# AdaLN pooling and attention layers with experts, then convolution and attention blocks

A Trainium2 kernel in Tile, and a series of changes to it. Each change is traced through the code, then its result is given.

The kernel keeps two activations, `x` (512 columns) and `xc` (256 columns), resident in SBUF. It runs a windowed pooling layer and an attention layer, each followed by a routed expert stage, and then convolution and attention blocks on `x`. The modulation vectors `mod[0]` and `mod[1]` are built four columns at a time by `adaln_block` or its halves `adaln_mm` and `adaln_end`, whose calls are spread among other work so that weight loads overlap it. Matmuls accumulate in eight PSUM banks from `psp`; `S`, `V` and `G` do the elementwise work on rotating SBUF tiles such as `t2p`, `s8p`, `hip` and `lop`. The framework records which instruction writes and reads each tile and inserts the semaphore waits, and a tile takes its slot at its first write.

## The inputs

The reference program's inputs, by name, type and shape:

~~~text
x: float32 [1, 512, 1024]
c: float32 [1, 1024]
ctx: float32 [1, 256, 1024]
c_ctx: float32 [1024]
w_mod: float32 [2, 1024, 6144]
b_mod: float32 [2, 6144]
norm1_g: float32 [2, 1024]
norm2_g: float32 [2, 1024]
pool_w: float32 [1, 4, 256, 256]
pool_b: float32 [1, 4, 256]
pool_ls: float32 [1, 1024]
attn_wqkv: float32 [1, 1024, 1536]
attn_qg: float32 [1, 64]
attn_kg: float32 [1, 64]
attn_wo: float32 [1, 1024, 1024]
sgu_win: float32 [0, 1024, 2048]
sgu_bin: float32 [0, 2048]
sgu_lng: float32 [0, 1024]
sgu_lnb: float32 [0, 1024]
sgu_ws: float32 [0, 8, 128, 128]
sgu_bs: float32 [0, 8, 128]
sgu_wout: float32 [0, 1024, 1024]
moe_wrg: float32 [2, 1024, 4]
moe_brg: float32 [2, 4]
moe_wre: float32 [2, 1024, 16]
moe_bre: float32 [2, 16]
moe_wg: float32 [2, 16, 1024, 256]
moe_wu: float32 [2, 16, 1024, 256]
moe_wd: float32 [2, 16, 256, 1024]
positions_2: int32 [1, 512]
rel_bias_2: float32 [32, 24]
norm_gains_2: float32 [2, 4, 1024]
sb_w_qkv_2: float32 [1, 1024, 3072]
sb_w_o_2: float32 [1, 1024, 1024]
dil_w_qkv_2: float32 [1, 1024, 4608]
dil_w_o_2: float32 [1, 512, 1024]
mla_w_in_2: float32 [0, 1024, 672]
mla_q_norm_2: float32 [0, 384]
mla_w_qb_2: float32 [0, 384, 1536]
mla_kv_norm_2: float32 [0, 256]
mla_w_kvb_2: float32 [0, 256, 2048]
mla_w_o_2: float32 [0, 1024, 1024]
ffn_w_up_2: float32 [2, 1024, 5632]
ffn_conv_w_2: float32 [2, 3, 5632]
ffn_conv_b_2: float32 [2, 5632]
ffn_w_down_2: float32 [2, 2816, 1024]
~~~

## The kernel

This version passes the check below. Parts that the changes do not touch are left out, as marked.

~~~python
import math
import numpy as np
import concourse.bass as bass
import concourse.mybir as mybir
from concourse.masks import make_identity
F32 = mybir.dt.float32
F32R = mybir.dt.float32r
F16 = mybir.dt.float16
BF16 = mybir.dt.bfloat16
I32 = mybir.dt.int32
AF = mybir.ActivationFunctionType
ALU = mybir.AluOpType
AX = mybir.AxisListType
ds = bass.ds
D = 1024
NCH = 8
T = 512
TC = 256
EPS = 1e-6
NEG = -1e30
NEXP = 16
FF = 2816
NFF = 22
_VEC = {}
# ... lines 25 to 31 left out
NVEC = _nv
def _ff_chunk(b, j):
    return (0 if j < 2 else NFF) + 2 * b + (j % 2)
class K:
    pass
def build(tc, A, out, stop=None, dbg=None):
    nc = tc.nc
    V, S, G, PE = nc.vector, nc.scalar, nc.gpsimd, nc.tensor
    import contextlib
    es = contextlib.ExitStack()
    const = es.enter_context(tc.tile_pool(name="const", bufs=1))
    pers = es.enter_context(tc.tile_pool(name="pers", bufs=1))
    rawp = es.enter_context(tc.tile_pool(name="raw", bufs=3))
    hip = es.enter_context(tc.tile_pool(name="whi", bufs=4))
    lop = es.enter_context(tc.tile_pool(name="wlo", bufs=4))
    t2p = es.enter_context(tc.tile_pool(name="t2", bufs=10))
    s8p = es.enter_context(tc.tile_pool(name="s8", bufs=10))
    smp = es.enter_context(tc.tile_pool(name="sm", bufs=1))
    psp = es.enter_context(tc.tile_pool(name="ps", bufs=8, space=bass.MemoryType.PSUM))
    drp = es.enter_context(tc.tile_pool(name="dr", bufs=1, space=bass.MemoryType.DRAM))
    ph = K()
    class phase:
        def __init__(self, **n):
            self.n = n
        def __enter__(self):
            self.es = contextlib.ExitStack()
            for name, n in self.n.items():
                setattr(ph, name, self.es.enter_context(tc.tile_pool(name=nm(name), bufs=n)))
        def __exit__(self, *e):
            self.es.close()
            for name in self.n:
                setattr(ph, name, None)
    uid = [0]
    def nm(p):
        uid[0] += 1
        return f"{p}{uid[0]}"
    def PS(dt=F32):
        return psp.tile([128, 512], dt, tag="ps", name=nm("ps"))
    def s8(dt=F32):
        return s8p.tile([128, 2048], dt, tag="s8", name=nm("s8"))
# ... lines 72 to 78 left out
    def t2(dt=F32, n=512):
        return t2p.tile([128, 516], dt, tag="t2", name=nm("t2"))[:, 0:n]
    def s8r():
        return s8(F32R)
    def tv(shape, dt=F32):
        n = math.prod(shape)
        t = t2p.tile([128, 516 if dt == F32 else 1032], dt, tag="t2", name=nm("tv"))[:, 0:n]
        ax = "abcd"[: len(shape)]
        return t.rearrange(f"p ({' '.join(ax)}) -> p {' '.join(ax)}", **dict(zip(ax, shape)))
    def t2r():
        return t2p.tile([128, 516], F32R, tag="t2", name=nm("t2r"))[:, 0:512]
    def sm(shape, dt=F32, tag=None):
        n = nm("sm")
        return smp.tile(shape, dt, tag=tag or n, name=n)
    def gsm(shape, dt=F32, tag=None):
        n = nm("g")
        return ph.g.tile(shape, dt, tag=tag or n, name=n)
    mm = PE.matmul
    ident = const.tile([128, 128], F32, name="ident")
    make_identity(nc, ident)
    vec = const.tile([128, NVEC], F32, name="vec")
    S.dma_start(vec, A["vec"])
    zero1 = const.tile([128, 1], F32, name="zero1")
    V.memset(zero1, 0.0)
    ones = const.tile([128, 1], F32, name="ones")
    V.memset(ones, 1.0)
    ones128 = const.tile([128, 128], F32, name="ones128")
    V.memset(ones128, 1.0)
    def vc(name, i=0, n=1):
        o = _VEC[name] + i
        return vec[:, o : o + n]
    def dump(name, ap):
        if dbg is not None and name in dbg:
            nc.sync.dma_start(dbg[name], ap)
    x = pers.tile([128, NCH, T], F32, name="x")
    xc = pers.tile([128, NCH, TC], F32, name="xc")
    for h in range(2):
        nc.sync.dma_start(x[:, 4 * h : 4 * h + 4, :], A["xT"][:, 4 * h : 4 * h + 4, :])
    def transpose(dst, src, idt=None):
        PE.transpose(dst, src, ident if idt is None else idt)
    epst = const.tile([128, 1], F32, name="epst")
    V.memset(epst, EPS)
    def rstd_from(ss, scale, shape, tag, o=None):
        wide_ = shape[1] > 32
        def tmp(sfx):
            return t2(n=shape[1]) if wide_ else sm(shape, tag=tag + sfx)
        r = tmp("_r")
        S.activation(r, ss, AF.Sqrt, scale=scale, bias=epst)
        y = tmp("_y")
        V.reciprocal(y, r)
        q = tmp("_q")
        V.scalar_tensor_tensor(q, y, -0.5, y, op0=ALU.mult, op1=ALU.mult)
        V.tensor_scalar(r, ss, scale, EPS, op0=ALU.mult, op1=ALU.add)
        V.tensor_tensor(q, q, r, op=ALU.mult)
        if o is None:
            o = sm(shape, tag=tag + "_o")
        V.scalar_tensor_tensor(o, q, 1.5, y, op0=ALU.add, op1=ALU.mult)
        return o
    def bcast(r, n):
        ps = PS()
        for b in range(n // 128):
            transpose(ps[:, b * 128 : b * 128 + 128], r[:, b : b + 1].to_broadcast([128, 128]))
        return ps
    class SumSq:
        def __init__(self, n, engs=(V, G)):
            self.n, self.engs, self.acc, self.k = n, engs, {}, 0
        def add(self, ap):
            i = self.k % len(self.engs)
            self.k += 1
            if i not in self.acc:
                self.acc[i] = t2()
                S.activation(self.acc[i][:, : self.n], ap, AF.Square)
            else:
                q = t2()
                S.activation(q[:, : self.n], ap, AF.Square)
                self.engs[i].tensor_tensor(self.acc[i][:, : self.n], self.acc[i][:, : self.n], q[:, : self.n], op=ALU.add)
        def compact(self, tag):
            nb, na = self.n // 128, len(self.acc)
            ps = PS()
            for b in range(nb):
                for i in range(na):
                    mm(ps[:, b : b + 1], self.acc[i][:, b * 128 : b * 128 + 128], ones, start=(i == 0), stop=(i == na - 1))
            return rstd_from(ps[:, :nb], 1.0 / D, [128, nb], tag)
    nsplit = [0]
    def split_w(raw, n=1024):
        hi = hip.tile([128, 1024], F32R, tag="hi", name=nm("hi"))
        lo = lop.tile([128, 1024], F32R, tag="lo", name=nm("lo"))
        S.copy(hi[:, :n], raw)
        eng = G if nsplit[0] % 4 == 3 else V
        nsplit[0] += 1
        eng.tensor_tensor(lo[:, :n], raw, hi[:, :n], op=ALU.subtract)
        return hi, lo
    nraw = [0]
    ring = []
    def load_raw(src, n=2048):
        slots = [rawp] * 3
        if getattr(ph, "rawx", None) is not None:
            slots.append(ph.rawx)
        slots += ring
        pool = slots[nraw[0] % len(slots)]
        nraw[0] += 1
        raw = pool if pool in ring else pool.tile([128, 2048], F32, tag="raw", name=nm("raw"))
# ... lines 181 to 183 left out
    def mm3(ps, ahi, alo, bhi, blo, start, stop):
        mm(ps, ahi, bhi, start=start, stop=False)
        mm(ps, ahi, blo, start=False, stop=False)
        mm(ps, alo, bhi, start=False, stop=stop)
    cs = const.tile([128, NCH, 32], F32, name="cs")
    V.memset(cs, 0.0)
    S.activation(cs[:, :, 0], vc("c", 0, 8), AF.Silu)
    S.activation(cs[:, :, 1], vc("c_ctx", 0, 8), AF.Silu)
    mod = [pers.tile([128, 48, 2], F32, name=f"mod{l}") for l in range(2)]
    def adaln_block(l, nb):
        adaln_mm(l, nb)
        adaln_end(l, nb)
    adps = {}
    def adaln_mm(l, nb):
        ps = adps[l, nb] = PS()
        for u in range(2):
            raw = load_raw(A["wmod"][l, nb, :, 2048 * u : 2048 * u + 2048])
            for kk in range(4):
                mm(ps[32 * kk : 32 * kk + 32, :], cs[:, 4 * u + kk, :], raw[:, 512 * kk : 512 * kk + 512],
                   start=(u == 0), stop=(u == 1), tile_position=(0, 32 * kk))
    def adaln_end(l, nb):
        ev = t2()
        S.copy(ev, adps.pop((l, nb)))
        pt = PS()
        for b in range(4):
            transpose(pt[:, b * 128 : b * 128 + 128], ev[:, b * 128 : b * 128 + 128])
        m = mod[l][:, 4 * nb : 4 * nb + 4, :]
        V.reduce_sum(m, pt.rearrange("p (b g r) -> p b r g", g=4, r=32)[:, :, 0:2, :], axis=AX.X)
        V.tensor_tensor(m, m, vc("b_mod", 48 * l + 4 * nb, 4).rearrange("p (b o) -> p b o", o=1).to_broadcast([128, 4, 2]),
                        op=ALU.add)
    def gain_mod(l, normname, chunk, r, tag):
        a = sm([128, 8], tag=tag)
        V.scalar_tensor_tensor(a, mod[l][:, 8 * chunk : 8 * chunk + 8, r], 1.0, vc(normname, 8 * l, 8),
                               op0=ALU.add, op1=ALU.mult)
        return a
    def shift(l, chunk, r):
        return mod[l][:, 8 * chunk : 8 * chunk + 8, r]
    phs = contextlib.ExitStack()
    phs.enter_context(phase(rawx=1, g=1))
    ring.extend(s8() for _ in range(4))
    rows = [(x, T, 0), (xc, TC, 1)]
    corr = const.tile([128, 4, 16], F32, name="corr")
    S.dma_start(corr, A["corr"])
    S.dma_start(xc, A["ctxT"])
    poolw = s8()
    S.dma_start(poolw, A["poolw"])
    npw = [0]
    def wide():
        npw[0] += 1
        if npw[0] % 2:
            return hip.tile([128, 1024], F32, tag="hi", name=nm("pw"))
        return lop.tile([128, 1024], F32, tag="lo", name=nm("pw"))
    def stats(r):
        xr, n, _ = rows[r]
        ss = SumSq(n)
        for c in range(NCH):
            ss.add(xr[:, c, :])
        return ss
    def half_cols(r, h):
        a = sm([128, 4], tag=f"a1_{r}{h}")
        V.scalar_tensor_tensor(a, mod[0][:, 8 + 4 * h : 12 + 4 * h, r], 1.0, vc("norm1_g", 4 * h, 4),
                               op0=ALU.add, op1=ALU.mult)
        return a
    def half_gate(r, h):
        g_ = sm([128, 4], tag=f"gl{r}{h}")
        V.tensor_tensor(g_, mod[0][:, 16 + 4 * h : 20 + 4 * h, r], vc("pool_ls", 4 * h, 4), op=ALU.mult)
        b_ = sm([128, 4], tag=f"glb{r}{h}")
        V.tensor_tensor(b_, g_, vc("pool_b", 4 * h, 4), op=ALU.mult)
        return g_, b_
    rb, a1, gl, pooled = {}, {}, {}, {}
    ssq = [SumSq(T), SumSq(TC)]
    hps = {}
    def pool_pre(r, g):
        xr, n, _ = rows[r]
        hps[r, g] = []
        for k in range(2):
            c = 2 * g + k
            hp = wide()
            V.memset(hp[:, 0:8], 0.0)
            V.memset(hp[:, 8 + n : 16 + n], 0.0)
            tmp = t2()
            V.scalar_tensor_tensor(tmp[:, :n], xr[:, c, :], a1[r, c // 4][:, c % 4 : c % 4 + 1], rb[r][:, :n],
                                   op0=ALU.mult, op1=ALU.mult)
            S.activation(hp[:, 8 : 8 + n], tmp[:, :n], AF.Identity, bias=shift(0, 0, r)[:, c : c + 1])
            hps[r, g].append(hp)
    def pool_win(r, g):
        xr, n, _ = rows[r]
        w = 2 << g
        ps_p = []
        E = G if r else V
        for k in range(2):
            hp = hps[r, g][k]
            cur = hp
            lo_, hi_ = 0, n + 16
            for stp in range(g + 1):
                nx = wide()
                if stp == 0:
                    lo_ += 1
                    E.tensor_tensor(nx[:, lo_:hi_], cur[:, lo_ - 1 : hi_ - 1], cur[:, lo_:hi_], op=ALU.add)
                else:
                    dlt = 1 << (stp - 1)
                    lo_ += dlt
                    hi_ -= dlt
                    E.tensor_tensor(nx[:, lo_:hi_], cur[:, lo_ - dlt : hi_ - dlt], cur[:, lo_ + dlt : hi_ + dlt],
                                    op=ALU.add)
                cur = nx
            E.tensor_tensor(cur[:, 8:16], cur[:, 8:16], corr[:, g, 0:8], op=ALU.mult)
            E.tensor_tensor(cur[:, n : n + 8], cur[:, n : n + 8], corr[:, g, 8:16], op=ALU.mult)
            p = t2()
            V.scalar_tensor_tensor(p[:, :n], cur[:, 8 : 8 + n], 1.0 / w, hp[:, 8 : 8 + n],
                                   op0=ALU.mult, op1=ALU.subtract)
            ps_p.append(p)
        pooled[r, g] = ps_p
    def pool_back(r, g):
        xr, n, _ = rows[r]
        ps_p = pooled.pop((r, g))
        g_, b_ = gl[r, g // 2]
        for f in range(2):
            c = 2 * g + f
            ps = PS()
            for k in range(2):
                mm(ps[:, :n], poolw[:, (2 * g + k) * 256 + f * 128 : (2 * g + k) * 256 + f * 128 + 128],
                   ps_p[k][:, :n], start=(k == 0), stop=(k == 1))
            ev = t2()
            S.activation(ev[:, :n], ps[:, :n], AF.Identity, scale=g_[:, c % 4 : c % 4 + 1], bias=b_[:, c % 4 : c % 4 + 1])
            G.tensor_tensor(xr[:, c, :], xr[:, c, :], ev[:, :n], op=ALU.add)
    def pool_sq(r, g):
        for f in range(2):
            ssq[r].add(rows[r][0][:, 2 * g + f, :])
    rowi = const.tile([128, 128], F32, name="rowi")
    coli = const.tile([128, 1], F32, name="coli")
    rowi_i = t2p.tile([128, 516], I32, tag="t2", name="rowi_i")[:, 0:128]
    coli_i = t2p.tile([128, 516], I32, tag="t2", name="coli_i")[:, 0:1]
# ... lines 317 to 320 left out
    tri = const.tile([128, 128], BF16, name="tri")
    V.tensor_scalar(tri, rowi, coli, None, op0=ALU.is_gt)
    onesb = const.tile([128, 128], BF16, name="onesb")
    V.memset(onesb, 1.0)
    pri = const.tile([128, 4], F32, name="pri")
    V.tensor_scalar(pri, rowi[:, 0:4], -1.0, 4.0, op0=ALU.mult, op1=ALU.add)
    ebase = {}
    for cap in (128, 96):
        ebase[cap] = const.tile([128, 32], F32, name=f"ebase{cap}")
        V.tensor_scalar(ebase[cap], rowi[:, 0:32], float(cap), None, op0=ALU.mult)
    rbias = const.tile([128, 2, 20], F32, name="rbias")
    S.dma_start(rbias, A["rbias"].rearrange("(o l) e -> o l e", o=1).to_broadcast([128, 2, 20]))
    def bc(ap, shape):
        return ap.to_broadcast(shape)
    def moe_start(l, segs, cap):
        st = K()
        st.l, st.cap = l, cap
        st.segs, st.ntb = [], 0
        for xr, n, r in segs:
            q = K()
            q.xr, q.n, q.r, q.nb, q.tb0, q.psl = xr, n, r, n // 128, st.ntb, None
            st.ntb += q.nb
            st.segs.append(q)
        st.h2d = drp.tile([st.ntb * 128, D], F32, name=f"h2d{l}")
        st.ytok = drp.tile([2 * st.ntb * 128 + 128, D], F32, name=f"ytok{l}")
        st.LG = gsm([128, st.ntb, 20], tag="LG")
        st.wr = gsm([128, NCH, 32], tag="wr")
        S.dma_start(st.wr, A["wr"][:, l])
        st.trs = []
        return st
    def hch(q, c):
        per = 2048 // q.n
        return q.hts[c // per][:, (c % per) * q.n : (c % per) * q.n + q.n]
    def moe_chunk(st, i, c):
        q = st.segs[i]
        if q.psl is None:
            q.psl = PS()
            q.hts = [s8() for _ in range(NCH * q.n // 2048)]
            q.a2 = gain_mod(st.l, "norm2_g", 4, q.r, f"a2_{q.r}")
        S.activation(hch(q, c), q.xr[:, c, :], AF.Copy, scale=q.a2[:, c : c + 1])
        k = c % 4
        mm(q.psl[32 * k : 32 * k + 32, : q.n], st.wr[:, c, :], hch(q, c), start=(c < 4), stop=(c >= 4),
           tile_position=(0, 32 * k))
    def moe_shift(st, i):
        q = st.segs[i]
        b2 = shift(st.l, 3, q.r)
        pc = PS()
        for c in range(NCH):
            mm(pc[:, 0:20], b2[:, c : c + 1].to_broadcast([128, 128]), st.wr[:, c, 0:20],
               start=(c == 0), stop=(c == NCH - 1))
        q.cst = gsm([128, 1, 20], tag=f"cst{i}")
        V.tensor_tensor(q.cst[:, 0, :], pc[:, 0:20], rbias[:, st.l, :], op=ALU.add)
        q.b2r = half("b2")
        for h_ in range(2):
            pt = PS()
            for c in range(4):
                transpose(pt[:, c * 128 : c * 128 + 128], b2[:, 4 * h_ + c : 4 * h_ + c + 1].to_broadcast([128, 128]))
            S.copy(q.b2r[:, 512 * h_ : 512 * h_ + 512], pt)
    def moe_close(st, i, ss):
        q = st.segs[i]
        n, nb = q.n, q.nb
        ev = t2()
        S.copy(ev[:, :n], q.psl[:, :n])
        q.rs = ss.compact(f"n2_{q.r}")
        pt = PS()
        for b in range(nb):
            transpose(pt[:, b * 128 : b * 128 + 128], ev[:, b * 128 : b * 128 + 128])
        lg = st.LG[:, q.tb0 : q.tb0 + nb, :]
        V.reduce_sum(lg, pt[:, :n].rearrange("p (b q m) -> p b m q", q=4, m=32)[:, :, 0:20, :], axis=AX.X)
        V.tensor_tensor(lg, lg, bc(q.rs.rearrange("p (b o) -> p b o", o=1), [128, nb, 20]), op=ALU.mult)
        V.tensor_tensor(lg, lg, bc(q.cst, [128, nb, 20]), op=ALU.add)
        def tr(b):
            ht = half("ht")
            for h_ in range(2):
                pt = PS()
                for c in range(4):
                    transpose(pt[:, c * 128 : c * 128 + 128], hch(q, 4 * h_ + c)[:, b * 128 : b * 128 + 128])
                S.activation(ht[:, 512 * h_ : 512 * h_ + 512], pt, AF.Copy, scale=q.rs[:, b : b + 1])
            G.tensor_tensor(ht, ht, q.b2r, op=ALU.add)
            G.dma_start(st.h2d[(q.tb0 + b) * 128 : (q.tb0 + b) * 128 + 128, :], ht)
        st.trs += [lambda b=b: tr(b) for b in range(nb)]
    def moe_tr(st, n):
        for _ in range(min(n, len(st.trs))):
            st.trs.pop(0)()
    def moe_run(st, side={}, chunk=None, done=None):
        l, segs, cap, ntb, LG, h2d, ytok = st.l, st.segs, st.cap, st.ntb, st.LG, st.h2d, st.ytok
        NT = ntb * 128
        nov = (2 * NT) // cap
        nblk = NEXP + nov
        N = ntb
        eb = ebase[cap]
        moe_tr(st, 2)
        gl_ = LG[:, :, 0:4]
        el_ = LG[:, :, 4:20]
# ... lines 415 to 434 left out
        M = gsm([128, 2, N, 16], tag="M")
        for j, o_ in enumerate((oh1, oh2)):
            V.tensor_tensor(M[:, j].rearrange("p n (g i) -> p n g i", g=4),
                            bc(goh.rearrange("p n (g o) -> p n g o", o=1), [128, N, 4, 4]),
# ... lines 439 to 442 left out
        pos_ps = psn[:, 0 : N * 16].rearrange("p (n e) -> p n e", e=16)
        mm(psn[:, 0 : N * 16], tri, Mb.rearrange("p n e -> p (n e)"), start=True, stop=(N == 1))
        for b in range(N - 1):
            for b2_ in range(b + 1, N):
                mm(pos_ps[:, b2_, :], onesb, Mb[:, b, :], start=False, stop=(b == N - 2 and b2_ == N - 1))
        pcn = PS()
        for b in range(N):
            mm(pcn[:, 0:16], onesb, Mb[:, b, :], start=(b == 0), stop=(b == N - 1))
        moe_tr(st, 2)
        J = -(-NT // cap) - 1
# ... lines 453 to 490 left out
        for j in range(2):
            ohr = t2p.tile([128, 1032], F16, tag="t2", name=nm("ohr"))[:, 0 : N * 128].rearrange("p (n r) -> p n r", r=128)
# ... lines 493 to 529 left out
        def gather_rows(dst, col):
            G.indirect_dma_start(out=dst, out_offset=None, in_=h2d[:, :],
                                 in_offset=bass.IndirectOffsetOnAxis(ap=col, axis=0))
        def scatter_rows(col, src):
            G.indirect_dma_start(out=ytok[:, :], out_offset=bass.IndirectOffsetOnAxis(ap=col, axis=0),
                                 in_=src, in_offset=None)
        xg, xs_, pgs, hid, wgu = {}, {}, {}, {}, {}
        def gather(e):
            xg[e] = half("xg")
            gather_rows(xg[e][0:cap, :], idx[0:cap, e : e + 1])
# ... lines 540 to 552 left out
        def weights(e):
            for u in range(2):
                raw = load_raw(A["mgu"][l, e, :, 2048 * u : 2048 * u + 2048])
                wgu[e, u] = [split_w(raw[:, 1024 * s_ : 1024 * s_ + 1024]) for s_ in range(2)]
# ... lines 557 to 605 left out
        for e in range(NEXP + 1):
# ... lines 607 to 610 left out
            if e < NEXP:
                if e > 0:
                    weights(e)
                gate_up(e)
            if e + 3 < NEXP:
                gather(e + 3)
            if e > 0:
                down(e - 1)
            if e == 2:
                wt, ovi = late()
            if e == NEXP - 2:
                diags()
            for f in side.get(e, ()):
                f()
        nov_r = nc.values_load(ovi[0:1, nov : nov + 1], min_val=0, max_val=nov)
        with tc.For_i(0, nov_r, 1) as i:
            eid = nc.sync.value_load(ovi[0:1, ds(i, 1)], min_val=0, max_val=15)
            ic = gsm([128, 1], I32, tag="ic")
            nc.sync.dma_start(ic[0:cap, :], idx[0:cap, ds(i + NEXP, 1)])
            oc = gsm([128, 1], I32, tag="oc")
            nc.sync.dma_start(oc[0:cap, :], dst[0:cap, ds(i + NEXP, 1)])
            xg = s8()
            gather_rows(xg[0:cap, 0:1024], ic[0:cap, :])
# ... lines 634 to 641 left out
            for u in range(2):
                raw = rawp.tile([128, 2048], F32, tag="raw", name=nm("raw"))
                nc.sync.dma_start(raw, A["mgu"][l, ds(eid, 1), :, 2048 * u : 2048 * u + 2048].rearrange("a p c -> p (a c)"))
                for kk in range(4):
                    k = 4 * u + kk
                    mm(pg[0:cap, :], xt[:, k * cap : k * cap + cap], raw[:, 512 * kk : 512 * kk + 512],
                       start=(k == 0), stop=(k == 7))
            sg = t2()
# ... lines 650 to 656 left out
            raw = rawp.tile([128, 2048], F32, tag="raw", name=nm("raw"))
            nc.sync.dma_start(raw, A["mdn"][l, ds(eid, 1)].rearrange("a p c -> p (a c)"))
            yt = s8()
            for nb_ in range(2):
                py = PS()
                for k in range(2):
                    mm(py[0:cap, :], hh[:, k * cap : k * cap + cap],
                       raw[:, 1024 * k + 512 * nb_ : 1024 * k + 512 * nb_ + 512], start=(k == 0), stop=(k == 1))
                S.copy(yt[0:cap, 512 * nb_ : 512 * nb_ + 512], py[0:cap, :])
# ... lines 666 to 673 left out
                              ytok[0 : 2 * NT, :].rearrange("(j t) d -> t j d", j=2)[tb * 128 : tb * 128 + 128])
            return y
        ys = [fetch(*a) for a in todo]
        for i, (q, b) in enumerate(todo):
            y = ys[i]
            per = 512 // q.n
            g2 = shift(l, 5, q.r)
            if b == 0:
                q.bank = {}
                ss = SumSq(q.n)
            for c in range(NCH):
                if c // per not in q.bank:
                    q.bank[c // per] = PS()
                reg = q.bank[c // per][:, (c % per) * q.n : (c % per) * q.n + q.n]
                for j in range(2):
                    mm(reg[:, b * 128 : b * 128 + 128], y[:, 1024 * j + c * 128 : 1024 * j + c * 128 + 128],
                       dw[2 * (q.tb0 + b) + j], start=(j == 0), stop=(j == 1))
                if b == q.nb - 1:
                    V.scalar_tensor_tensor(q.xr[:, c, :], reg, g2[:, c : c + 1], q.xr[:, c, :], op0=ALU.mult, op1=ALU.add)
                    if chunk:
                        chunk(q.r, c)
                    ss.add(q.xr[:, c, :])
            if b == q.nb - 1:
                done(q.r, ss)
    rowi1 = const.tile([128, 32], F32, name="rowi1")
    V.tensor_scalar(rowi1, rowi[:, 0:32], 1.0, None, op0=ALU.add)
    tidc = const.tile([128, 6], F32, name="tidc")
    for b in range(6):
        V.tensor_scalar(tidc[:, b : b + 1], coli, 128.0 * b, None, op0=ALU.add)
    tidc2, spill = {}, {}
    for n_ in (6, 4):
        t_ = const.tile([128, 2 * n_, 2], F32, name=f"tidc2_{n_}")
        for j in range(2):
            V.tensor_copy(t_[:, n_ * j : n_ * j + n_, 0], tidc[:, 0:n_])
            V.tensor_scalar(t_[:, n_ * j : n_ * j + n_, 1], tidc[:, 0:n_], 128.0 * n_ * j + 1.0, None, op0=ALU.add)
        tidc2[n_] = t_
        p_ = const.tile([128, 1], F32, name=f"spill{n_}")
        V.tensor_scalar(p_, coli, 256.0 * n_ + 1.0, None, op0=ALU.add)
        spill[n_] = p_
    sss = [stats(0)]
    adaln_block(0, 0)
    rb[0] = bcast(sss[0].compact("n1_0"), T)
    sss.append(stats(1))
    adaln_block(0, 2)
    for r in range(2):
        a1[r, 0] = half_cols(r, 0)
    seq = [(0, 0), (0, 1), (1, 0), (1, 1), (0, 2), (0, 3), (1, 2), (1, 3)]
    pool_pre(*seq[0])
    rb[1] = bcast(sss[1].compact("n1_1"), TC)
    mst = moe_start(0, rows, 128)
    adorder = [4, 1, 3, 5, 8, 9, 6, 7]
    ready = []
    for i in range(len(seq) + 2):
        if 1 <= i <= 8:
            adaln_end(0, adorder[i - 1])
        if i == 1:
            for r in range(2):
                gl[r, 0] = half_gate(r, 0)
        if i == 3:
            for r in range(2):
                a1[r, 1] = half_cols(r, 1)
        if i == 4:
            for r in range(2):
                gl[r, 1] = half_gate(r, 1)
        if i < 8:
            adaln_mm(0, adorder[i])
        if 1 <= i <= len(seq):
            pool_back(*seq[i - 1])
        if i + 1 < len(seq):
            pool_pre(*seq[i + 1])
        if i < len(seq):
            pool_win(*seq[i])
        if i >= 2:
            pool_sq(*seq[i - 2])
            ready.append(seq[i - 2])
        if i >= 6:
            for _ in range(min(3, len(ready))):
                r, g = ready.pop(0)
                for c in (2 * g, 2 * g + 1):
                    moe_chunk(mst, r, c)
        if i == 8:
            moe_shift(mst, 0)
            moe_close(mst, 0, ssq[0])
            moe_tr(mst, 2)
            moe_shift(mst, 1)
    moe_close(mst, 1, ssq[1])
    dump("xa0", x)
    dump("sa0", xc)
    if stop == "pool":
        phs.close()
        es.close()
        return
    class Slabs:
        def __init__(self, nch, n=T):
            self.n = n
            self.per = 2048 // n
            nt = -(-nch // self.per)
            self.h = [s8r() for _ in range(nt)]
            self.l = [s8r() for _ in range(nt)]
        def _ap(self, ts, c):
            o = (c % self.per) * self.n
            return ts[c // self.per][:, o : o + self.n]
        def hi(self, c):
            return self._ap(self.h, c)
        def lo(self, c):
            return self._ap(self.l, c)
        def __call__(self, c):
            return self.hi(c), self.lo(c)
    def norm_split(r, ss):
        xr, n, _ = rows[r]
        rbp = bcast(ss.compact(f"n1_{r}"), n)
        a_ = gain_mod(1, "norm1_g", 1, r, f"a1_{r}")
        b_ = shift(1, 0, r)
        h = Slabs(NCH, n)
        for c in range(NCH):
            tmp = t2()
            V.scalar_tensor_tensor(tmp[:, :n], xr[:, c, :], a_[:, c : c + 1], rbp[:, :n], op0=ALU.mult, op1=ALU.mult)
            S.activation(h.hi(c), tmp[:, :n], AF.Identity, bias=b_[:, c : c + 1])
            V.scalar_tensor_tensor(h.lo(c), tmp[:, :n], b_[:, c : c + 1], h.hi(c), op0=ALU.add, op1=ALU.subtract)
        return h
    later = lambda l, nb: lambda: adaln_block(l, nb)
    hs = {}
    def to_layer1(r, ss):
        hs[r] = norm_split(r, ss)
    side = {2 + 2 * i: [later(*b)] for i, b in enumerate([(1, 0), (1, 2), (1, 1), (1, 3), (0, 10), (0, 11)])}
    side[NEXP] = [later(1, 4), later(1, 5), later(1, 6)]
    moe_run(mst, side, done=to_layer1)
    hx, hc = hs[0], hs[1]
    phs.close()
    dump("xb0", x)
    dump("sb0", xc)
    if stop == "moe0":
        es.close()
        return
    def units(kc):
        o, k = [], 0
# ... lines 810 to 813 left out
    def nothing():
        pass
    def gemm_fm(wsrc, blocks, kc, rhs, consume, n=T, fill=nothing, first=None):
        us = units(kc)
        for nb in blocks:
            banks = [None] * 4
            for ui, (k0, nk) in enumerate(us):
                raw = load_raw(wsrc(nb)[:, k0 * 512 : (k0 + nk) * 512], nk * 512)
                parts = []
# ... lines 823 to 826 left out
                def one(f, part):
# ... lines 828 to 832 left out
                    mm3(banks[f][:, :n], hi[:, sl_], lo[:, sl_], bh, bl, k == 0, k == kc - 1)
                if ui == len(us) - 1:
                    for f in range(4):
                        for part in parts:
                            one(f, part)
                        if first is not None:
                            first()
                            first = None
                        consume(nb, f, banks[f])
                        fill()
                else:
                    for part in parts:
                        for f in range(4):
                            one(f, part)
                        fill()
    def gemm_8(wsrc, kc, rhs, consume):
        banks = [PS() for _ in range(8)]
        for k0 in range(0, kc, 2):
            raw = load_raw(wsrc[:, k0 * 1024 : (k0 + 2) * 1024])
            parts = [(k0 + j,) + split_w(raw[:, 1024 * j : 1024 * j + 1024]) + rhs(k0 + j) for j in range(2)]
            def one(f, part):
                k, hi, lo, bh, bl = part
                sl_ = slice(f * 128, f * 128 + 128)
                mm3(banks[f], hi[:, sl_], lo[:, sl_], bh, bl, k == 0, k == kc - 1)
            if k0 == kc - 2:
                for f in range(8):
                    for part in parts:
                        one(f, part)
                    consume(f, banks[f])
            else:
                for part in parts:
                    for f in range(8):
                        one(f, part)
    def gemm_tm(wsrc, blocks, kc, lhs, ntb, consume, fill=nothing, first=None):
        us = units(kc)
        for nb in blocks:
            banks = [PS() for _ in range(ntb)]
            for ui, (k0, nk) in enumerate(us):
                raw = load_raw(wsrc(nb)[:, k0 * 512 : (k0 + nk) * 512], nk * 512)
                parts = []
# ... lines 873 to 877 left out
                def one(tb, part):
                    k, hi, lo, o = part
                    ah, al = lhs(k, tb)
                    mm3(banks[tb], ah, al, hi[:, o : o + 512], lo[:, o : o + 512], k == 0, k == kc - 1)
# ... lines 882 to 897 left out
    qkg = const.tile([128, 2, 64], F32, name="qkg")
# ... lines 899 to 910 left out
    ktok = ph.sx.tile([128, 2048], F32, tag="sx", name="ktok")
# ... lines 912 to 914 left out
    def head_rstd(ps, nh):
# ... lines 916 to 920 left out
        return rstd_from(v, 1.0 / 64, [128, nh], f"hn{nh}")
    def head_norm(ps, nh, rs=None, eng=V):
        w = nh * 64
        if rs is None:
# ... lines 925 to 928 left out
        return qn
    def apply_rope(dst, qn, nh, j, tb, eng=V):
        w = nh * 64
        ra = t2()
# ... lines 933 to 941 left out
    def kv_out(tb0, lat):
        def f(nb, tb, ps):
            qn = head_norm(ps, 4)
            if lat:
                apply_rope(kview[:, tb0 + tb, :], qn, 4, 1, tb)
            else:
                V.tensor_tensor(kview[:, tb0 + tb, :].rearrange("p (h e) -> p h e", e=64),
                                qn[:, 0:256].rearrange("p (h e) -> p h e", e=64),
                                bc(qkg[:, 1:2, :], [128, 4, 64]), op=ALU.mult)
            S.copy(vview[:, tb0 + tb, :], ps[:, 256:512])
        return f
    def q_rest(nb, tb, src, rs, eng):
        qn = head_norm(src, 8, rs, eng)
        qr = t2()
        apply_rope(qr, qn, 8, 0, tb, eng)
        qv = qr.rearrange("p (h e) -> p h e", e=64)
        q4 = qst[tb][:, nb * 1024 : nb * 1024 + 1024].rearrange("p (h e) -> p h e", e=128)
        S.copy(q4[:, :, 0:64], qv)
        G.tensor_tensor(q4[:, :, 64:128], qv, q4[:, :, 0:64], op=ALU.subtract)
# ... lines 961 to 971 left out
    def k_stack(kvh):
        ks = s8r()
        kv4 = ks[:, 0:1536].rearrange("p (t e) -> p t e", e=256)
        ksrc = kview[:, :, kvh * 64 : kvh * 64 + 64]
        S.copy(kv4[:, :, 0:64], ksrc)
        G.tensor_copy(kv4[:, :, 64:128], kv4[:, :, 0:64])
        G.tensor_tensor(kv4[:, :, 128:192], ksrc, kv4[:, :, 0:64], op=ALU.subtract)
        G.memset(kv4[:, :, 192:256].bitcast(F32), 0.0)
        KTs[kvh] = [kv4, None]
# ... lines 981 to 989 left out
    def och(c):
        return on[c // 4][:, (c % 4) * 512 : (c % 4) * 512 + 512]
    def k_trans(kvh, i):
        if i == 0:
            KTs[kvh][1] = s8r()
        kv4, KT = KTs[kvh]
        pt = PS()
        for j in range(4):
            part, kt = divmod(4 * i + j, 6)
            transpose(pt[:, j * 128 : j * 128 + 128], kv4[:, kt, part * 128 : part * 128 + 128].bitcast(F32))
        (S.copy if i % 2 else V.tensor_copy)(KT[:, i * 512 : i * 512 + 512], pt)
    def q_trans(hd):
# ... lines 1002 to 1004 left out
        QT = t2r()
# ... lines 1006 to 1008 left out
    def scores(t):
        hd, qb = divmod(t, 4)
        KT = KTs[hd // 4][1]
# ... lines 1012 to 1026 left out
    def exps(t):
# ... lines 1028 to 1032 left out
        P = hip.tile([128, 1024], F32, tag="hi", name=nm("P"))
# ... lines 1034 to 1036 left out
    def p_trans(t):
        P = st_[t]
        PT = lop.tile([128, 1024], F32, tag="lo", name=nm("PT"))
# ... lines 1040 to 1047 left out
    def p_evac_b(t):
        PT, pts = st_[t]
        S.copy(PT[:, 512:768], pts[1][:, 0:256])
    def p_evac_a(t):
        PT, pts = st_[t]
        V.tensor_copy(PT[:, 0:512], pts[0])
    def pv(t):
# ... lines 1055 to 1059 left out
        PT = st_.pop(t)[0]
        for kc in range(6):
            mm(po[o : o + 64, qb * 128 : qb * 128 + 128], vview[:, kc, (hd // 4) * 64 : (hd // 4) * 64 + 64],
               PT[:, kc * 128 : kc * 128 + 128], start=(kc == 0), stop=(kc == 5), tile_position=(0, o))
    nrm = {}
# ... lines 1065 to 1084 left out
    NT_ = 64
    LT, LV = 2, 3
    for t in range(NT_ + LV + 3):
# ... lines 1088 to 1105 left out
        if t < NT_:
            hd, qb = divmod(t, 4)
            if qb == 2 and hd < 15:
                q_trans(hd + 1)
            kv, w = divmod(t, 16)
            if kv < 3 and w == 5:
                k_stack(kv + 1)
            if kv < 3 and w in (8, 9, 11):
                k_trans(kv + 1, {8: 0, 9: 1, 11: 2}[w])
            if t in (20, 36, 52):
                adaln_block(1, 7 + t // 26)
            if t < 28 and t % 7 == 3:
                q_rest(1, t // 7, *qlater[t // 7], G)
    phs.close()
    phs.enter_context(phase(rawx=1, g=1))
    mst = moe_start(1, rows[:1], 96)
    moe_shift(mst, 0)
    g1 = shift(1, 2, 0)
    ss1 = SumSq(T)
    def wo_out(c, ps):
        V.scalar_tensor_tensor(x[:, c, :], ps, g1[:, c : c + 1], x[:, c, :], op0=ALU.mult, op1=ALU.add)
        moe_chunk(mst, 0, c)
        ss1.add(x[:, c, :])
    def split_to(src):
        ph_, pl_ = t2r(), t2r()
        S.copy(ph_, src)
        V.tensor_tensor(pl_, src, ph_, op=ALU.subtract)
        return ph_, pl_
# ... lines 1134 to 1139 left out
    def gains(i, j, c):
        return vc("gains", 32 * i + 8 * j + c)
    def split_x(c, h, i, j):
        S.activation(h.hi(c), x[:, c, :], AF.Copy, scale=gains(i, j, c))
        V.scalar_tensor_tensor(h.lo(c), x[:, c, :], gains(i, j, c), h.hi(c), op0=ALU.mult, op1=ALU.subtract)
    ring.extend(s8() for _ in range(4))
    hs.clear()
    def to_block2(r, c):
        if c == 0:
            hs["h"] = Slabs(NCH)
        split_x(c, hs["h"], 0, 0)
    moe_close(mst, 0, ss1)
    moe_run(mst, {0: [later(1, 10)], 1: [later(1, 11)]}, chunk=to_block2, done=lambda r, ss: hs.update(ss=ss))
    phs.close()
    dump("xb1", x)
# ... lines 1155 to 1157 left out
    def token_factor(ss, tag):
        rs = ss.compact(tag)
        rbp = bcast(rs, T)
        rb_ = smp.tile([128, T], F32, tag="rb4", name=nm("rbs"))
        S.copy(rb_, rbp)
        return rs, rb_
    class Mout:
        def __init__(self):
            self.t = [s8(), s8()]
            self.ss = SumSq(T)
        def ch(self, c):
            return self.t[c // 4][:, (c % 4) * 512 : (c % 4) * 512 + 512]
        def take(self, c, ps):
            self.ss.add(ps)
            V.tensor_copy(self.ch(c), ps)
    def sandwich(m, i, j, nxt):
        rs = m.ss.compact("sw")
        rbp = bcast(rs, T)
        h = Slabs(NCH) if nxt else None
        ss = SumSq(T) if nxt else None
        for c in range(NCH):
            V.scalar_tensor_tensor(m.ch(c), m.ch(c), gains(i, j, c), rbp, op0=ALU.mult, op1=ALU.mult)
            V.tensor_tensor(x[:, c, :], x[:, c, :], m.ch(c), op=ALU.add)
            if nxt:
                split_x(c, h, *nxt)
                ss.add(x[:, c, :])
            else:
                nc.sync.dma_start(out[:, c, :], x[:, c, :])
        return h, ss
    def conv_ffn(i, h, ss):
        tf = {}
        def first():
            tf["b"] = token_factor(ss, "ff")[1]
        prod = [s8() for _ in range(6)]
        def pch(k):
            return prod[k // 4][:, (k % 4) * 512 : (k % 4) * 512 + 512]
# ... lines 1194 to 1203 left out
        def take(nb, f, ps):
            ch = _ff_chunk(nb, f)
            a = conv(ch, ps)
            if f < 2:
                S.activation(a[:, 0:T], a[:, 0:T], AF.Silu)
                gate[f] = a
            else:
                V.tensor_tensor(pch(2 * nb + f - 2), gate[f - 2][:, 0:T], a[:, 0:T], op=ALU.mult)
        gemm_fm(lambda nb: A["up"][i, nb], range(11), 8, h, take, first=first)
        def rhs(k):
            ph_, pl_ = t2r(), t2r()
# ... lines 1215 to 1223 left out
    tf = {}
    def first():
        tf["c"], tf["b"] = token_factor(ss, "sb")
    vS = [s8(), s8()]
    def v_out(nb, tb, ps):
        S.activation(vS[tb // 2][:, (tb % 2) * 1024 + (nb - 4) * 512 : (tb % 2) * 1024 + (nb - 4) * 512 + 512], ps,
                     AF.Copy, scale=tf["c"][:, tb : tb + 1])
    hl = lambda k, tb: (h.hi(k)[:, tb * 128 : tb * 128 + 128], h.lo(k)[:, tb * 128 : tb * 128 + 128])
    qk, on = {}, {}
    def qk_out(qd, f, ps):
        if f == 0:
            qk[qd] = s8()
        V.tensor_tensor(qk[qd][:, f * 512 : f * 512 + 512], ps, tf["b"], op=ALU.mult)
    def och(c):
        return on[c // 4][:, (c % 4) * 512 : (c % 4) * 512 + 512]
# ... lines 1239 to 1249 left out
    def sb_front(qd, ti):
# ... lines 1251 to 1259 left out
        s1 = ph.t2x.tile([128, 516], F32, tag="t2x", name=nm("s1"))[:, 0:512] if ti < 6 else t2()
# ... lines 1261 to 1314 left out
        def f():
            for _ in range(per):
                if len(work) - len(steps) < n:
                    steps.pop(0)()
# ... lines 1319 to 1339 left out
    def wo_take(nb, f, ps):
        m.take(4 * nb + f, ps)
        if f == 3:
            cache.clear()
# ... lines 1344 to 1356 left out
    tf = {}
    def first():
        tf["c"], tf["b"] = token_factor(ss, "dl")
    relb = const.tile([33, 24], F32, name="relb")
# ... lines 1361 to 1364 left out
    bvd = drp.tile([24, 384], F32, name="bvd")
# ... lines 1366 to 1371 left out
    def diag(g, n):
        per = 512 // n
        bt = []
        for i in range(8 // per):
            b = ph.t2x.tile([128, 516], F32, tag="t2x", name=nm("bt"))
# ... lines 1377 to 1380 left out
        return bt
    def byres(ap):
        return ap.rearrange("p (l r) -> p r l", r=4)
    def res(ap):
        return ap.rearrange("p (r l) -> p r l", r=4)
    grp = {}
# ... lines 1387 to 1391 left out
        def qk_out(nb, f, ps):
            dst = (q.q if nb < 3 else q.k)[:, f * 512 : f * 512 + 512]
            V.tensor_tensor(sh(dst), pv(ps), pv(tf["b"]), op=ALU.mult)
        gemm_fm(lambda nb: A["dilqkv"][nb], [g, 3 + g], 8, h, qk_out, first=hook, fill=fill)
        q.v = s8()
        def v_out(nb, tb, ps):
            S.activation(q.v[:, tb * 512 : tb * 512 + 512], ps, AF.Copy,
                         scale=tf["c" if g == 0 else "p"][:, tb : tb + 1])
        def hl(k, tb):
            if g == 0:
                return [ap[:, tb * 128 : tb * 128 + 128] for ap in (h.hi(k), h.lo(k))]
            return [byres(ap)[:, tb, :] for ap in (h.hi(k), h.lo(k))]
        gemm_tm(lambda nb: A["dilqkv"][nb], [6 + g], 8, hl, 4, v_out, fill=fill)
    def dil_steps(g):
# ... lines 1406 to 1408 left out
        q.md = ph.g.tile([128, 4, 16], F32, name=f"md{g}")
# ... lines 1410 to 1478 left out
    class Feed:
        def __init__(self, steps, skip=0):
            self.steps = list(steps)
            self.skip = skip
# ... lines 1483 to 1487 left out
        def drain(self):
            while self.steps:
                self.steps.pop(0)()
# ... lines 1491 to 1499 left out
    for g in range(2):
# ... lines 1501 to 1503 left out
        if g == 0:
            mdd = drp.tile([512, 16], F32, name="mdd")
            S.dma_start(mdd.rearrange("(b p) e -> p b e", p=128), grp[0].md)
            mn = ph.g.tile([128, 4, 16], F32, name="mn")
# ... lines 1508 to 1563 left out
def _pack(w):
    k, n = w.shape
    return np.ascontiguousarray(
        w.reshape(k // 128, 128, n // 512, 512).transpose(2, 1, 0, 3)).reshape(n // 512, 128, -1)
def _rows(w):
    return np.ascontiguousarray(w.reshape(-1, 128, 1024).transpose(1, 0, 2)).reshape(128, -1)
def _cols(v):
    return np.ascontiguousarray(v.reshape(-1, 128).T)
def _bucket(d):
    if d < 16:
        return d
    v = np.log(np.float32(d) / np.float32(16)) / np.float32(math.log(128)) * np.float32(16)
    return min(16 + int(v), 31)
# ... lines 1577 to 1630 left out
def kernel(**inputs):
# ... lines 1632 to 1636 left out
    for name, a in layout(inputs).items():
        arrays[f"in_{name}_dram"] = a
        aps[name] = nc.dram_tensor(f"in_{name}_dram", a.shape, mybir.dt.from_np(a.dtype), kind="ExternalInput").ap()
    out = nc.dram_tensor("out_0_dram", (128, 8, T), F32, kind="ExternalOutput").ap()
# ... lines 1641 to 1646 left out
~~~

## The check

Each version is built for the chip and then run in the instruction-level simulator with its race detector on. The run must end, and the outputs must be finite and agree with the reference within bounds. A version can fail by a data race (a PSUM bank conflict among them), a semaphore race, a deadlock, NaN or inf, wrong values, a read of memory that it has not written, or a refusal by the build. The simulator fills memory that was never written with NaN and refuses most reads of bytes that still belong to an earlier tile. Tile gives a tile its slot at its first write; tiles of one tag take their slots in the order in which the code first writes them, while other ready work may be reordered; a deadlock over slots is found when the kernel is built.

## Change 1, to the kernel above

~~~diff
--- before.py
+++ after.py
@@ -1113,7 +1113,7 @@
             if kv < 3 and w in (8, 9, 11):
                 k_trans(kv + 1, {8: 0, 9: 1, 11: 2}[w])
             if t in (20, 36, 52):
-                adaln_block(1, 7 + t // 26)
+                adaln_block(1, 7 + t // 20)
             if t < 28 and t % 7 == 3:
                 q_rest(1, t // 7, *qlater[t // 7], G)
     phs.close()
~~~

The change replaces the divisor 26 by 20 in the block index passed to `adaln_block` at steps 20, 36 and 52 of the attention loop. Two things are to be checked: whether every column of `mod[1]` that `moe_shift` reads through `shift(1, 3, 0)` has been written by then, and whether each call at those steps leaves its block of `mod[1]` with the right values.

`adaln_end` writes `mod[l][:, 4 * nb : 4 * nb + 4, :]`, so block `nb` fills four of the 48 columns. The removed line computed 7, 8 and 9 at steps 20, 36 and 52. The new one computes 7 + 20 // 20 = 8, 7 + 36 // 20 = 8 and 7 + 52 // 20 = 9. `side` supplies blocks 0 to 6 of layer 1, and `later(1, 10)` and `later(1, 11)` come after the attention loop, so block 7, columns 28 to 31, has lost its call.

`shift(1, 3, 0)` is `mod[1][:, 24:32, 0]`. Behind the loop, `moe_shift(mst, 0)` feeds `b2[:, c : c + 1]` to the `pc` matmuls for `c` from 0 to 7. Values 0 to 3 fall in block 6, which `side[NEXP]` wrote. At `c` = 4 the matmul reads column 28 of `mod[1]`, which was never filled.

For the calls that do run, `V.reduce_sum(m, ...)` overwrites `m` before the bias is added, so computing block 8 twice leaves the same values in it. Block 9 is right as well. The read of column 28 breaks the version.

Verdict: it reads memory that it has not written, or goes out of bounds.

Result: the version read memory that it had not written, or went out of bounds.

~~~text
RuntimeError: Attempt to read data for sbuf tensor mod1_108 (id: 16) accessed memory that's uninitialized
~~~

## Change 2, to the kernel above

This one passes the check and is taken as given; a later change starts from it.

~~~diff
--- before.py
+++ after.py
@@ -284,11 +284,11 @@
                     dlt = 1 << (stp - 1)
                     lo_ += dlt
                     hi_ -= dlt
-                    E.tensor_tensor(nx[:, lo_:hi_], cur[:, lo_ - dlt : hi_ - dlt], cur[:, lo_ + dlt : hi_ + dlt],
+                    V.tensor_tensor(nx[:, lo_:hi_], cur[:, lo_ - dlt : hi_ - dlt], cur[:, lo_ + dlt : hi_ + dlt],
                                     op=ALU.add)
                 cur = nx
-            E.tensor_tensor(cur[:, 8:16], cur[:, 8:16], corr[:, g, 0:8], op=ALU.mult)
-            E.tensor_tensor(cur[:, n : n + 8], cur[:, n : n + 8], corr[:, g, 8:16], op=ALU.mult)
+            V.tensor_tensor(cur[:, 8:16], cur[:, 8:16], corr[:, g, 0:8], op=ALU.mult)
+            V.tensor_tensor(cur[:, n : n + 8], cur[:, n : n + 8], corr[:, g, 8:16], op=ALU.mult)
             p = t2()
             V.scalar_tensor_tensor(p[:, :n], cur[:, 8 : 8 + n], 1.0 / w, hp[:, 8 : 8 + n],
                                    op0=ALU.mult, op1=ALU.subtract)
@@ -402,7 +402,7 @@
     def moe_tr(st, n):
         for _ in range(min(n, len(st.trs))):
             st.trs.pop(0)()
-    def moe_run(st, side={}, chunk=None, done=None):
+    def moe_run(st, side={}, after={}, chunk=None, done=None):
         l, segs, cap, ntb, LG, h2d, ytok = st.l, st.segs, st.cap, st.ntb, st.LG, st.h2d, st.ytok
         NT = ntb * 128
         nov = (2 * NT) // cap
~~~

## Change 3, on top of change 2

~~~diff
--- before.py
+++ after.py
@@ -134,31 +134,33 @@
             o = sm(shape, tag=tag + "_o")
         V.scalar_tensor_tensor(o, q, 1.5, y, op0=ALU.add, op1=ALU.mult)
         return o
+    def rms_compact(acc, n, tag):
+        nb = n // 128
+        ps = PS()
+        for b in range(nb):
+            mm(ps[:, b : b + 1], acc[:, b * 128 : b * 128 + 128], ones, start=True, stop=True)
+        return rstd_from(ps[:, :nb], 1.0 / D, [128, nb], tag)
     def bcast(r, n):
         ps = PS()
         for b in range(n // 128):
             transpose(ps[:, b * 128 : b * 128 + 128], r[:, b : b + 1].to_broadcast([128, 128]))
         return ps
     class SumSq:
-        def __init__(self, n, engs=(V, G)):
-            self.n, self.engs, self.acc, self.k = n, engs, {}, 0
+        def __init__(self, n, eng=None):
+            self.acc = t2()
+            self.n = n
+            self.first = True
+            self.eng = eng or V
         def add(self, ap):
-            i = self.k % len(self.engs)
-            self.k += 1
-            if i not in self.acc:
-                self.acc[i] = t2()
-                S.activation(self.acc[i][:, : self.n], ap, AF.Square)
+            if self.first:
+                S.activation(self.acc[:, : self.n], ap, AF.Square)
+                self.first = False
             else:
                 q = t2()
                 S.activation(q[:, : self.n], ap, AF.Square)
-                self.engs[i].tensor_tensor(self.acc[i][:, : self.n], self.acc[i][:, : self.n], q[:, : self.n], op=ALU.add)
+                self.eng.tensor_tensor(self.acc[:, : self.n], self.acc[:, : self.n], q[:, : self.n], op=ALU.add)
         def compact(self, tag):
-            nb, na = self.n // 128, len(self.acc)
-            ps = PS()
-            for b in range(nb):
-                for i in range(na):
-                    mm(ps[:, b : b + 1], self.acc[i][:, b * 128 : b * 128 + 128], ones, start=(i == 0), stop=(i == na - 1))
-            return rstd_from(ps[:, :nb], 1.0 / D, [128, nb], tag)
+            return rms_compact(self.acc, self.n, tag)
     nsplit = [0]
     def split_w(raw, n=1024):
         hi = hip.tile([128, 1024], F32R, tag="hi", name=nm("hi"))
@@ -270,7 +272,6 @@
         xr, n, _ = rows[r]
         w = 2 << g
         ps_p = []
-        E = G if r else V
         for k in range(2):
             hp = hps[r, g][k]
             cur = hp
@@ -279,7 +280,7 @@
                 nx = wide()
                 if stp == 0:
                     lo_ += 1
-                    E.tensor_tensor(nx[:, lo_:hi_], cur[:, lo_ - 1 : hi_ - 1], cur[:, lo_:hi_], op=ALU.add)
+                    V.tensor_tensor(nx[:, lo_:hi_], cur[:, lo_ - 1 : hi_ - 1], cur[:, lo_:hi_], op=ALU.add)
                 else:
                     dlt = 1 << (stp - 1)
                     lo_ += dlt
@@ -680,7 +681,7 @@
             g2 = shift(l, 5, q.r)
             if b == 0:
                 q.bank = {}
-                ss = SumSq(q.n)
+                ss = SumSq(q.n, G)
             for c in range(NCH):
                 if c // per not in q.bank:
                     q.bank[c // per] = PS()
@@ -695,6 +696,8 @@
                     ss.add(q.xr[:, c, :])
             if b == q.nb - 1:
                 done(q.r, ss)
+            for f in after.get(i, ()):
+                f()
     rowi1 = const.tile([128, 32], F32, name="rowi1")
     V.tensor_scalar(rowi1, rowi[:, 0:32], 1.0, None, op0=ALU.add)
     tidc = const.tile([128, 6], F32, name="tidc")
@@ -712,50 +715,51 @@
         spill[n_] = p_
     sss = [stats(0)]
     adaln_block(0, 0)
-    rb[0] = bcast(sss[0].compact("n1_0"), T)
+    rb[0] = bcast(rms_compact(sss[0].acc, T, "n1_0"), T)
     sss.append(stats(1))
     adaln_block(0, 2)
     for r in range(2):
         a1[r, 0] = half_cols(r, 0)
     seq = [(0, 0), (0, 1), (1, 0), (1, 1), (0, 2), (0, 3), (1, 2), (1, 3)]
     pool_pre(*seq[0])
-    rb[1] = bcast(sss[1].compact("n1_1"), TC)
+    rb[1] = bcast(rms_compact(sss[1].acc, TC, "n1_1"), TC)
     mst = moe_start(0, rows, 128)
-    adorder = [4, 1, 3, 5, 8, 9, 6, 7]
+    adorder = [4, 1, 3, 5, 8, 9, 6, 7, 10, 11]
     ready = []
     for i in range(len(seq) + 2):
-        if 1 <= i <= 8:
-            adaln_end(0, adorder[i - 1])
-        if i == 1:
-            for r in range(2):
-                gl[r, 0] = half_gate(r, 0)
-        if i == 3:
-            for r in range(2):
-                a1[r, 1] = half_cols(r, 1)
-        if i == 4:
-            for r in range(2):
-                gl[r, 1] = half_gate(r, 1)
-        if i < 8:
+        if i < len(adorder):
             adaln_mm(0, adorder[i])
-        if 1 <= i <= len(seq):
-            pool_back(*seq[i - 1])
         if i + 1 < len(seq):
             pool_pre(*seq[i + 1])
         if i < len(seq):
             pool_win(*seq[i])
+        if 1 <= i <= len(seq):
+            pool_back(*seq[i - 1])
         if i >= 2:
             pool_sq(*seq[i - 2])
             ready.append(seq[i - 2])
+        if i < len(adorder):
+            adaln_end(0, adorder[i])
+        if i == 0:
+            for r in range(2):
+                gl[r, 0] = half_gate(r, 0)
+        if i == 2:
+            for r in range(2):
+                a1[r, 1] = half_cols(r, 1)
+        if i == 3:
+            for r in range(2):
+                gl[r, 1] = half_gate(r, 1)
         if i >= 6:
             for _ in range(min(3, len(ready))):
                 r, g = ready.pop(0)
                 for c in (2 * g, 2 * g + 1):
                     moe_chunk(mst, r, c)
+        if i == 7:
+            moe_shift(mst, 0)
+            moe_shift(mst, 1)
         if i == 8:
-            moe_shift(mst, 0)
             moe_close(mst, 0, ssq[0])
             moe_tr(mst, 2)
-            moe_shift(mst, 1)
     moe_close(mst, 1, ssq[1])
     dump("xa0", x)
     dump("sa0", xc)
@@ -795,9 +799,8 @@
     hs = {}
     def to_layer1(r, ss):
         hs[r] = norm_split(r, ss)
-    side = {2 + 2 * i: [later(*b)] for i, b in enumerate([(1, 0), (1, 2), (1, 1), (1, 3), (0, 10), (0, 11)])}
-    side[NEXP] = [later(1, 4), later(1, 5), later(1, 6)]
-    moe_run(mst, side, done=to_layer1)
+    moe_run(mst, {2: [later(1, 0)], 4: [later(1, 2)], 6: [later(1, 1)], 8: [later(1, 3)]},
+            {i: [later(1, 4 + i)] for i in range(4)}, done=to_layer1)
     hx, hc = hs[0], hs[1]
     phs.close()
     dump("xb0", x)
~~~

The change gives `SumSq` one accumulator, reorders the pooling loop, and moves several `adaln_block` calls, some into `moe_run` through `after`. Two things are to be checked: whether the `ps` tiles of `adaln_block` calls made through `after` can get slots while `q.bank` is live, and whether `adaln_end` writes each `mod[0]` block before `half_gate`, `half_cols`, `moe_chunk` and `moe_shift` read it.

`psp` has 8 slots. For `q.n` = 512, `per` is 1, so `b == 0` opens 8 banks that live until `b` = 3, and an `adaln_block` from `after` in between waits for a slot. The matmuls for later `b` write banks that already hold slots and read `dw` and `y`, fetched into `ys` before the loop. They need nothing from the waiting block and can be scheduled past it. At `b` = 3 the first `V.scalar_tensor_tensor`, which needs no new tile, reads its bank and frees it. One slot is enough, since `S.copy(ev, ...)` releases `ps` before `pt` is first written. With `q.n` = 256 only 4 banks are held.

Block `nb` fills columns 4`nb` to 4`nb` + 3, and blocks 0 and 2 precede the loop, serving the `shift(0, 0, r)` bias of chunks 0 to 3 in `pool_pre` and `half_cols(r, 0)`. Inside it `adaln_end` stands above `half_gate`, `half_cols`, `moe_chunk` and `moe_shift`. Block 1 at `i` = 1 precedes the `pool_pre` at 3 that first reads column 4. Block 4 at `i` = 0 serves `half_gate(r, 0)`, block 3 at 2 `half_cols(r, 1)`, and block 5 at 3 `half_gate(r, 1)`. Blocks 8 and 9 at 4 and 5 precede `moe_chunk` at 6. Blocks 6 and 7 at 6 and 7 precede `moe_shift`. Blocks 10 and 11 at 8 and 9 precede `moe_run`, where `g2` exposes them.

Verdict: it passes the check.

Result: the version passed the check.

## Change 4, on top of change 3

~~~diff
--- before.py
+++ after.py
@@ -681,7 +681,7 @@
             g2 = shift(l, 5, q.r)
             if b == 0:
                 q.bank = {}
-                ss = SumSq(q.n, G)
+                ss = SumSq(q.n)
             for c in range(NCH):
                 if c // per not in q.bank:
                     q.bank[c // per] = PS()
@@ -696,8 +696,6 @@
                     ss.add(q.xr[:, c, :])
             if b == q.nb - 1:
                 done(q.r, ss)
-            for f in after.get(i, ()):
-                f()
     rowi1 = const.tile([128, 32], F32, name="rowi1")
     V.tensor_scalar(rowi1, rowi[:, 0:32], 1.0, None, op0=ALU.add)
     tidc = const.tile([128, 6], F32, name="tidc")
@@ -1115,8 +1113,8 @@
                 k_stack(kv + 1)
             if kv < 3 and w in (8, 9, 11):
                 k_trans(kv + 1, {8: 0, 9: 1, 11: 2}[w])
-            if t in (20, 36, 52):
-                adaln_block(1, 7 + t // 26)
+            if t in (20, 36):
+                adaln_block(1, 8 + t // 36)
             if t < 28 and t % 7 == 3:
                 q_rest(1, t // 7, *qlater[t // 7], G)
     phs.close()
@@ -1174,10 +1172,10 @@
             self.ss.add(ps)
             V.tensor_copy(self.ch(c), ps)
     def sandwich(m, i, j, nxt):
-        rs = m.ss.compact("sw")
+        rs = rms_compact(m.ss.acc, T, "sw")
         rbp = bcast(rs, T)
         h = Slabs(NCH) if nxt else None
-        ss = SumSq(T) if nxt else None
+        ss = SumSq(T, G) if nxt else None
         for c in range(NCH):
             V.scalar_tensor_tensor(m.ch(c), m.ch(c), gains(i, j, c), rbp, op0=ALU.mult, op1=ALU.mult)
             V.tensor_tensor(x[:, c, :], x[:, c, :], m.ch(c), op=ALU.add)
~~~

The change removes the `after` loop from `moe_run`, runs `adaln_block` at two attention steps instead of three, and swaps engines for two `SumSq` sums. Two things are to be checked: whether the `SumSq(T, G)` sum in `sandwich` is complete before its consumer compacts it, and whether every `mod[1]` block that `shift(1, 2, 0)` and `shift(1, 3, 0)` expose is written before it is read.

In `sandwich`, `SumSq(T, G)` makes one `Square` on `S` into `acc` and seven in-place adds on `G`, all on SBUF tiles. Each add reads the same partitions that its predecessor wrote. The matmuls of `rms_compact` read `acc`, so the framework makes them wait for the last add. This sum is complete when it is compacted.

`moe_run` is still passed `{i: [later(1, 4 + i)] for i in range(4)}`, but the deleted `for f in after.get(i, ()):` was what called those closures. They held blocks 4 to 7 of layer 1, columns 16 to 31. The attention loop now yields 8 + 20 // 36 = 8 and 8 + 36 // 36 = 9, so the step that wrote block 7 is gone too.

`shift(1, 3, 0)` covers columns 24 to 31. `moe_shift(mst, 0)` reads column 24 of `mod[1]` in its `pc` matmul at `c` = 0, and nothing has filled it. `shift(1, 2, 0)`, columns 16 to 23, is equally empty, but `g1` is only a view until `wo_out`, defined below `moe_shift`, consumes a later bank.

Verdict: it reads memory that it has not written, or goes out of bounds.

Result: the version read memory that it had not written, or went out of bounds.

~~~text
RuntimeError: Attempt to read data for sbuf tensor mod1_108 (id: 16) accessed memory that's uninitialized
~~~
